# A change to a kernel

A Trainium2 kernel in Tile. Each change is traced through the code before it is run; then its result is given, and at the end why.

## The inputs

From the reference program:

~~~python
D_MODEL = 1024
BATCH = 1
SEQ = 1024
DEPTH = 1
A_HEADS = 8
A_HEAD_DIM = 64
A_WIDTH = A_HEADS * A_HEAD_DIM
IDX_HEADS = 16
IDX_DIM = 32
TOPK_MAX = 256
QBLK = 128
REL_BUCKETS = 32
REL_MAX_DIST = 128
G_HEADS = 4
G_DK = 64
G_DV = 128
G_KW = G_HEADS * G_DK
G_VW = G_HEADS * G_DV
G_RANK = 16
G_TAU = 16.0
G_CHUNK = 64
N_GROUPS = 4
EXPERTS_PER_GROUP = 8
N_EXPERTS = N_GROUPS * EXPERTS_PER_GROUP
EXPERT_TOP_K = 2
D_EXPERT = 256
DN_ALPHA = (2.0 * DEPTH) ** 0.25
DN_BETA = (8.0 * DEPTH) ** -0.25
LN_EPS = 1e-5
SPLIT_SIZES = (A_WIDTH, A_WIDTH, A_WIDTH, IDX_HEADS * IDX_DIM, IDX_DIM, IDX_HEADS,
               G_KW, G_KW, G_VW, G_VW, G_RANK, D_MODEL, D_MODEL)
VALUE_SEGMENTS = (2, 8)
SPLIT_OFFSETS = tuple(int(v) for v in np.cumsum(SPLIT_SIZES)[:-1])
D_IN_PROJ = int(sum(SPLIT_SIZES))
kernel_name = "hybrid_dsa_gla_hmoe_deepnorm_adaln"
~~~

The reference program's inputs, by name, type and shape:

~~~text
x: float32 [1, 1024, 1024]
c: float32 [1, 1024]
rel_bias: float32 [32, 8]
w_ada: float32 [1, 1024, 6144]
b_ada: float32 [1, 6144]
w_in: float32 [1, 1024, 5696]
gla_w_gate: float32 [1, 16, 256]
gla_b_gate: float32 [1, 256]
gla_norm_g: float32 [1, 512]
w_branch_a: float32 [1, 512, 1024]
w_branch_b: float32 [1, 512, 1024]
w_out: float32 [1, 1024, 1024]
ln1_g: float32 [1, 1024]
ln1_b: float32 [1, 1024]
w_router_group: float32 [1, 1024, 4]
b_router_group: float32 [1, 4]
w_router_expert: float32 [1, 1024, 32]
b_router_expert: float32 [1, 32]
w_exp_gate: float32 [1, 32, 1024, 256]
w_exp_up: float32 [1, 32, 1024, 256]
w_exp_down: float32 [1, 32, 256, 1024]
ln2_g: float32 [1, 1024]
ln2_b: float32 [1, 1024]
~~~

## The kernel

This version passes the check below. Parts that the changes do not touch are left out, as marked.

~~~python
import math
from contextlib import ExitStack
import numpy as np
import concourse.bass as bass
import concourse.tile as tile
from concourse import mybir
from concourse._compat import with_exitstack
F32 = mybir.dt.float32
F32R = mybir.dt.float32r
BF = mybir.dt.bfloat16
I32 = mybir.dt.int32
U32 = mybir.dt.uint32
AF = mybir.ActivationFunctionType
OP = mybir.AluOpType
AX = mybir.AxisListType
PSUM = bass.MemoryType.PSUM
DRAM = bass.MemoryType.DRAM
D = 1024
S = 1024
NT = S // 128
KT = D // 128
H = 8
DH = 64
IH = 16
GH = 4
NE = 32
DE = 256
NV = 48
NO = 16
NEG = -1.0e38
EBUF = 4
NX = 3
NG0 = 4
NG1 = 2
STK_K = 1.5
STK_W = 4.5
STK_M = 3.5
IDXF = 1.25
TKF = 1.03
TKO = 0.05
DVF = 1.2
GLD = 2.9
FDX = (0, 7)
FPS = (3, 5)
FX0 = 4
NPE = 2
NEW = 1
NEW2 = 1
RING = 4
NEY = 3
KL7 = 5
GTK = 4
GTV = (1, 3, 5, 7)
FET = {0: 2, 4: 2, 5: 3, 6: 1, 7: 2}
RANK = {"Q": 1.02, "R": -32.9, "E": 0.61, "N": -0.69, "T": 0.94, "C": -2.85, "A": 1.07, "H": -53.3, "L": -53.4,
        "D": 0.9, "B": 0.92, "Z": -24.1, "Wh": 0.31, "Oh": 0.29, "Ol": -58.7, "pair": -19.4, "M": 0.65, "aP": -29.1,
        "aX": 0.69, "aS": 1.54, "aU": -12.92, "ag": -39.18, "oD": 0.34, "oH": 2.78, "oL": -3.26, "ad": 0.16,
        "ah": 2.01, "al": -15.69}
SGP = (2, 4, 6)
SW0 = 7
STK_0 = 0.0
SF1 = 4
SWB = 6
FE1 = 0
FE0 = 3
EPS = 1e-5
ALPHA = 2.0 ** 0.25
TOPK = 256
BIG = -1.0e30
OFF_AQ, OFF_AK, OFF_AV, OFF_IQ, OFF_IK = 0, 512, 1024, 1536, 2048
OFF_GQ, OFF_GK, OFF_GV, OFF_GR, OFF_GLR = 2096, 2352, 2608, 3120, 3632
# ... lines 72 to 78 stand in the diff
    d = np.arange(384) - 128
    dist = np.maximum(d, 0)
    df = np.maximum(dist, 1).astype(np.float32)
    large = 16 + (np.log(df / np.float32(16)) / np.float32(math.log(8.0)) * np.float32(16)).astype(np.int32)
    b = np.where(dist < 16, dist, np.minimum(large, 31))
    oh = np.zeros((32, 384), np.float32)
    oh[b, np.arange(384)] = 1.0
    oh[31] -= 1.0
    return np.ascontiguousarray(oh[:, ::-1])
class Order:
    LATENCY, CHANGE = 0.12, 0.15
    def __init__(self, **room):
        self.room, self.todo, self.taken, self.given = room, {}, {r: {} for r in room}, {r: {} for r in room}
        self.before = ()
    def given_before(self, *names):
        self.before = names
    def add(self, name, engines, time, do, after=(), takes=(), gives=(), mode=None, lag=0.0):
        rank = RANK.get(name[0] if isinstance(name[0], str) else "pair", 0.0)
        self.todo[name] = (engines, time, do, after, takes, gives, mode, rank, lag)
    def start_of(self, name, free, done, mode):
        engines, time, _, after, takes, _, m, rank, _ = self.todo[name]
        if any(a not in done for a in after):
            return None
        at = 0.0
        for r in takes:
            n = len(self.taken[r])
            if n >= self.room[r]:
                if n - self.room[r] not in self.given[r]:
                    return None
                at = max(at, self.given[r][n - self.room[r]])
        best = None
        for e, t in zip(engines, time if isinstance(time, tuple) else (time,) * len(engines)):
            st = max([at, free.get(e, 0.0)] + [done[a][0] + (self.LATENCY if done[a][1] != e else 0.0) for a in after])
            st += self.CHANGE if m and m != mode else 0.0
            best = min(best or (st, e, t), (st, e, t), key=lambda x: x[0] + x[2])
        return (best[0] + rank, *best)
    def write(self):
        free, done, mode, out = {}, {n: (0.0, None) for n in self.before}, None, []
        while self.todo:
            found = {n: s for n in self.todo if (s := self.start_of(n, free, done, mode))}
            name = min(found, key=lambda n: found[n][0])
            _, st, e, t = found[name]
            _, _, do, _, takes, gives, m, _, lag = self.todo.pop(name)
            free[e] = st + t
            done[name] = st + t + lag, e
            mode = m or mode
            for r in takes:
                self.taken[r][name] = len(self.taken[r])
            for r, who in gives:
                self.given[r][self.taken[r][who]] = done[name][0] + self.LATENCY
            out.append((st, len(out), e, name, do))
        self.end = max(free.values())
        self.out = out = sorted(out, key=lambda x: x[:2])
        for _, _, e, _, do in out:
            do(e)
@with_exitstack
def block_kernel(ctx, tc, A, out, dbg=None, stop=99):
    nc = tc.nc
    dbg = dbg or {}
    ET = mybir.EngineType
    ALL = {ET.PE, ET.Activation, ET.DVE, ET.Pool}
    V, SC, PE, GP, SY = nc.vector, nc.scalar, nc.tensor, nc.gpsimd, nc.sync
    const = ctx.enter_context(tc.tile_pool(name="const", bufs=1))
    dram = ctx.enter_context(tc.tile_pool(name="dram", bufs=1, space=DRAM))
    small = ctx.enter_context(tc.tile_pool(name="small", bufs=4))
    jp = const.tile([128, 128], I32, name="jp")
    GP.iota(jp, pattern=[[1, 128]], base=0, channel_multiplier=-1)
    ident = const.tile([128, 128], F32, name="ident")
    V.tensor_scalar(ident, jp, 0.0, None, op0=OP.is_equal)
    cst = const.tile([128, 4], F32, name="cst")
    epsc, mhalf = cst[:, 0:2], cst[:, 2:4]
    V.memset(epsc, EPS)
    V.memset(mhalf, -0.5)
    def mm3(ps, ah, al, bh, bl, first, last):
        PE.matmul(ps, ah, bh, start=first, stop=False)
        PE.matmul(ps, ah, bl, start=False, stop=False)
        PE.matmul(ps, al, bh, start=False, stop=last)
    def rstd_of(mv, n, name):
        r = small.tile([128, n], F32, name=name)
# ... lines 158 to 174 left out
    def unit_load(cols):
        n = sum(c for _, c in cols)
# ... lines 177 to 198 left out
        ps = begun[key, half] = pool.tile([128, 512], F32, name="pj")[:m]
        sl = slice(half * 512, half * 512 + 512)
        for k in range(4):
            mm3(ps, w[0][:, k, :m], w[1][:, k, :m], hTh[k][:, sl], hTl[k][:, sl], k == 0, False)
    with tc.tile_pool(name="st0", bufs=1) as s0, tc.tile_pool(name="st0w", bufs=2) as s0w, \
            tc.tile_pool(name="st0p", bufs=1, space=PSUM) as pp, \
            tc.tile_pool(name="st0t", bufs=2, space=PSUM) as pt:
        cc = s0.tile([128, KT], F32, name="cc")
        SC.dma_start(cc, A["c"].rearrange("o (k p) -> p (o k)", p=128))
        bb0 = []
        for f in range(2):
            bb = s0.tile([128, 256], F32, name=f"bada{f}")
            for j in range(4):
                c0 = j // 2 * 1024 + f * 512 + j % 2 * 256
                SC.dma_start(bb[32 * j:32 * j + 32], A["b_ada"][0:1, c0:c0 + 256].to_broadcast([32, 256]))
            bb0.append(bb)
        sg = s0.tile([128, KT], F32, name="sg")
        SC.activation(sg, cc, AF.Sigmoid)
        V.tensor_tensor(cc, cc, sg, op=OP.mult)
        V.tensor_copy(crep, cc[:, :, None].to_broadcast([128, KT, 32]))
        xs = [s0.tile([128, D], F32, name=f"x{t}") for t in range(NT)]
        xT = [s0.tile([128, S], F32, name=f"xT{k}") for k in range(KT)]
        aps0 = [pp.tile([128, 256], F32, name=f"adaps{f}") for f in range(2)]
        ccol = s0.tile([128, 2, KT], F32, name="ccol")
# ... lines 223 to 225 left out
        def part(f, k):
            w = s0w.tile([128, 2, 512], F32, name="wada", bufs=SWB)
            SY.dma_start(w, A["w_ada"][0, k * 128:(k + 1) * 128, :2 * D].rearrange(
                "p (j f n) -> p j f n", j=2, f=2)[:, :, f])
            for j in range(4):
                PE.matmul(aps0[f][32 * j:32 * j + 32], crep[:, k, :],
# ... lines 232 to 238 left out
        def transposed(half, k):
            tp = pt.tile([128, 512], F32, name="tp")
            for q in range(4):
                PE.transpose(tp[:, q * 128:(q + 1) * 128], xs[half * 4 + q][:, k * 128:(k + 1) * 128], ident)
            SC.activation(xT[k][:, half * 512:half * 512 + 512], tp, AF.Copy)
        def columns(f):
            V.tensor_tensor(bb0[f], aps0[f], bb0[f], op=OP.add)
            cps = pt.tile([128, 512], F32, name="tp")[:, :256].rearrange("p (b j) -> p b j", b=2)
            for b in range(2):
                PE.transpose(cps[:, b, :], bb0[f][:, b * 128:(b + 1) * 128], ident)
# ... lines 249 to 324 left out
    dgate = dram.tile([2 * D, S], F32, name="dgate")
    dada = dram.tile([4, D], F32, name="dada")
    def feat_group(w, m0, m, half, key=None):
        ps = begun.pop((key, half), None)
# ... lines 329 to 331 left out
        sl = slice(half * 512, half * 512 + 512)
        for k in range(k0, KT):
            mm3(ps, w[0][:, k, m0:m0 + m], w[1][:, k, m0:m0 + m], hTh[k][:, sl], hTl[k][:, sl],
# ... lines 335 to 338 left out
        ps = pj.tile([128, 512], F32, name="pj")[:, :256]
        sl = slice(t * 128, t * 128 + 128)
# ... lines 341 to 370 left out
    def stack_work():
        raw = stack_load(diq[512:544], 32)
        yield STK_0
        for half in range(2):
            ps = ipp[0].tile([128, S], F32, name="ips")[:, :512].rearrange("p (t c) -> p t c", c=128)
            for q in range(4):
                t = half * 4 + q
                PE.transpose(ps[:, q, :64], c0T[:, t * 128:(t + 1) * 128], ident[:64, :64])
# ... lines 379 to 406 left out
    def idx_work():
        for h in range(IH):
            while (h, "s") not in written or now[0] < written[h, "s"] + 2.6:
                yield 0.6
            for i in range(NT):
                n = (i + 1) * 128
                ps = ipp[0].tile([128, S], F32, name="ips")[:, :n]
                for c in range(0, n, 512):
                    e = min(c + 512, n)
                    PE.matmul(ps[:, c:e], stacks[h][:, i * 128:(i + 1) * 128], iks[:, c:e], start=True, stop=True)
# ... lines 417 to 428 left out
    def topk_work():
# ... lines 430 to 435 left out
        for r in range(TOPK // 8):
            for two in zip(order_[::2], order_[1::2]):
                m8 = [small.tile([128, 8], F32, name="m8", bufs=8) for _ in two]
# ... lines 439 to 459 left out
    def open_gla():
# ... lines 461 to 468 left out
        SY.dma_start(gl["ng"], A["gla_norm_g"][0:1].to_broadcast([128, 512]))
# ... lines 470 to 492 left out
    def decays(p):
# ... lines 494 to 498 left out
        for half in range(2):
            sl = slice(half * 512, half * 512 + 512)
            ps = gl["p"].tile([128, 512], F32, name="gkp")
            PE.matmul(ps, wg[32:48, p * 128:(p + 1) * 128], c0T[32:48, sl], start=True, stop=True)
# ... lines 503 to 516 left out
        b3 = b_.rearrange("p (n c) -> p n c", c=64)
        dec = GL[p]["dec"] = gl1.tile([128, 16], F32, name="gdec")
        SC.activation(dec, b3[:, :, 63], AF.Exp, scale=1.0 / 16)
        SC.activation(e_, b_, AF.Exp, scale=1.0 / 16)
        GP.tensor_tensor(lg.rearrange("p (n c) -> p n c", c=64), b3[:, :, 63:64].to_broadcast([128, 16, 64]), b3,
# ... lines 522 to 548 left out
    def gla_work(p):
        g, gpp, glw, attT = GL[p], gl["p"], gl["w"], gl["attT"]
        def scores_(t):
            tk = slice(t * 128, t * 128 + 128)
            kp = gpp.tile([128, 512], F32, name="gkp")
            PE.transpose(kp[:, :128], g["kst"][:, tk], ident)
# ... lines 555 to 557 left out
            for s in range(2):
                r = slice(64 * s, 64 * s + 64)
                PE.matmul(ap[:, s], g["kst"][r, tk], g["qrel"][r, tk], start=True, stop=True)
            at = attT[t % 2]
            V.copy_predicated(at, gl["mi"][:, None, :].to_broadcast([128, 2, 128]), ap)
# ... lines 563 to 565 left out
        def chunk(t, c, op, kt):
# ... lines 567 to 569 left out
            if n < 15:
                up = gpp.tile([128, 128], F32, name="gup")
                for s in range(2):
                    PE.matmul(up[64 * s:64 * s + 64], kt[cr, 64 * s:64 * s + 64],
# ... lines 574 to 579 left out
            if n:
                for s in range(2):
                    r = slice(64 * s, 64 * s + 64)
                    PE.matmul(op[cr, s], g["qin"][r, tc_], g["S"][r], start=False, stop=True, skip_group_check=True)
# ... lines 584 to 606 left out
        def store(t, ob):
            tp = gpp.tile([128, 512], F32, name="gkp")
            for s in range(2):
                PE.transpose(tp[:, s * 128:(s + 1) * 128], ob[:, s], ident)
# ... lines 611 to 618 left out
        for t in range(NT):
            kt, at = nx
            op = gpp.tile([128, 2, 512], F32, name="gop")[:, :, :128]
            for s in range(2):
                PE.matmul(op[:, s], at[:, s], g["v"][:, t, s * 128:(s + 1) * 128], start=True, stop=(t == 0),
# ... lines 624 to 668 left out
    def rel_bias(tb):
        with tc.tile_pool(name="bset", bufs=1, side="right") as bs, tc.tile_pool(name="bpp", bufs=2, space=PSUM) as bp:
# ... lines 671 to 680 left out
            PE.matmul(bps[:H, :384], rb, oh, start=True, stop=True)
# ... lines 682 to 688 left out
            for h in range(0, H, 2):
                bps = bp.tile([128, 512], F32, name="bps")
                PE.matmul(bps, anti, hk[:, h:h + 2].rearrange("p a b -> p (a b)"), start=True, stop=True)
# ... lines 692 to 713 left out
    def units():
        yield lambda _, w: [iq_tile(w, m) for m in range(2)], 0, [(OFF_IQ, 256)]
        yield lambda _, w: [iq_tile(w, m) for m in range(2, 4)], 0, [(OFF_IQ + 256, 256)]
        for _ in range(NG0):
# ... lines 718 to 782 left out
    def masks(p, i):
        n = (i + 1) * 128
        f = max(0, n - 256)
        T_["mb", p, i] = [apw.tile([128, 256], F32, name="amb")[:, :n - f] for _ in range(2)]
        for s, mb in enumerate(T_["mb", p, i]):
            GP.tensor_tensor(mb, acc[i][:, f:], tb[:, 2 * p + s, 256 - (n - f):], op=OP.add)
    def logits_(p, i, c, e):
        (qh, ql), (kh, kl) = QK[p, "q"], QK[p, "k"]
        tk = slice(i * 128, i * 128 + 128)
        ps = T_["asp", p, i, c] = app.tile([128, 2, 512], F32, name="asp", bufs=2)
        for j, (q_, k_) in enumerate(((qh, kh), (ql, kh), (qh, kl))):
            for s in range(2):
                r = slice(64 * s, 64 * s + 64)
                PE.matmul(ps[:, s, :e - c], q_[r, tk], k_[r, c:e], start=(j == 0), stop=(j == 2))
# ... lines 797 to 799 left out
    def smallest(p, i, c, e):
        n = (i + 1) * 128
        f = max(0, n - 256)
        if c == 0:
            T_["P", p, i] = [apw.tile([128, S], F32, name="aP", bufs=8)[:, :n] for _ in range(2)]
            T_["mx", p, i] = [small.tile([128, 5], F32, name="amx", bufs=8) for _ in range(2)]
            T_["o", p, i] = 0
        o, ps = T_["o", p, i], T_.pop(("asp", p, i, c))
# ... lines 808 to 823 left out
    def turned(p, u, j):
        js = slice(j * 128, j * 128 + 128)
        tp = T_["tp", p, u, j] = app.tile([128, 2, 256], F32, name="atp", bufs=2)
        for s in range(2):
            if j < 2 * u + 1:
                PE.transpose(tp[:, s, :128], T_["P", p, 2 * u][s][:, js], ident)
            PE.transpose(tp[:, s, 128:], T_["P", p, 2 * u + 1][s][:, js], ident)
# ... lines 831 to 838 left out
    def weighted(p, u, j):
# ... lines 840 to 843 left out
        for s in range(2):
            h = 2 * p + s
            PE.matmul(o[64 * s:64 * s + 64, c0:], vc[:, j, h * 64:(h + 1) * 64], th[:, s, c0:],
# ... lines 847 to 850 left out
        sl = slice(u * 256, u * 256 + 256)
# ... lines 852 to 861 left out
    def ada_bias(g):
        bb_ = T_["bada", g] = aq1.tile([128, 512], F32, name=f"bada{g}", bufs=1)
        for j in range(4):
            c0 = g * 2048 + j * 512
            SY.dma_start(bb_[32 * j:32 * j + 32], A["b_ada"][0:1, c0:c0 + 512].to_broadcast([32, 512]))
# ... lines 867 to 869 left out
    def ada_step(g, k):
# ... lines 871 to 873 left out
        for j in range(4):
            PE.matmul(T_["ada", g][32 * j:32 * j + 32], crep[:, k, :], w[:, j * 512:(j + 1) * 512],
# ... lines 876 to 892 left out
    def a_gates(f, half):
        sl = slice(half * 512, half * 512 + 512)
        T_["ag", f, half] = [gp_.tile([128, 512], F32, name="gate") for _ in range(2)]
        for g, r in zip(T_["ag", f, half], (f * 128, D + f * 128)):
            SY.dma_start(g, dgate[r:r + 128, sl])
    def b_rows(i):
        return slice(D + i % 8 * 128, D + (i % 8 + 1) * 128), slice(i // 8 * 512, i // 8 * 512 + 512)
# ... lines 900 to 926 left out
    ACT, DVE, POOL, TE, DMA = ("ACT",), ("DVE",), ("POOL",), ("PE",), ("DMA",)
    prev_q, prev_r = None, []
    for p in range(4):
        for i in range(8):
# ... lines 931 to 946 left out
            od.add(("E", p, i), ACT, 2 * (0.49 + n * 0.83e-3), run(powers, p, i), [("R", p, i, c) for c, _ in cs])
# ... lines 948 to 972 left out
    for g in (1, 2):
        od.add(("Bd", g), DMA, 1.6, run(ada_bias, g), [("Dd", g, 3)], lag=2.0)
        for k in range(KT):
            od.add(("Dd", g, k), DMA, 3.0, run(ada_load, g, k), takes=["wada"], lag=2.0)
            od.add(("D", g, k), TE, 0.9, run(ada_step, g, k), [("Dd", g, k)] + ([("D", g, k - 1)] if k else []),
                   [] if k else ["adaps"], [("wada", ("Dd", g, k))], "d")
        od.add(("F", g), DVE, 0.69, run(ada_out, g), [("D", g, KT - 1), ("Bd", g)], gives=[("adaps", ("D", g, 0))])
# ... lines 980 to 1009 left out
    if "oa" in dbg:
        with tc.tile_pool(name="dbgp", bufs=2) as dp:
# ... lines 1012 to 1027 left out
    SY.dma_start(br[:, :4], A["b_router_group"][0:1].to_broadcast([128, 4]))
    SY.dma_start(br[:, 8:], A["b_router_expert"][0:1].to_broadcast([128, 32]))
    dx1 = dram.tile([S, D], F32, name="dx1")
    dh2 = dram.tile([S, D], F32, name="dh2")
    dy = dram.tile([2 * S, D], F32, name="dy")
# ... lines 1033 to 1035 left out
    mT0 = [[pg.tile([128, 4, 512], F32R, name="pg") for _ in range(2)] for _ in range(2)]
    mT1 = [pg.tile([128, 2, KT, 128], F32R, name="pg") for _ in range(4)]
    wos = ExitStack()
    wo = wos.enter_context(tc.tile_pool(name="wo", bufs=1, side="right"))
    woh, wol = ([wo.tile([128, KT, 256], F32R, name=f"w{n}{u}") for u in range(4)] for n in ("hi", "lo"))
    lws = ExitStack()
    lpp = lws.enter_context(tc.tile_pool(name="lpp", bufs=1, space=PSUM))
    sums = lpp.tile([128, 512], F32, name="sums")
    pos = sums[:, :(NT + 1) * NE].rearrange("p (t e) -> p t e", e=NE)
    pls = [sums[:, 320:360], sums[:, 384:424]]
    tps = lpp.tile([128, NE], F32, name="tps")
    gps = lpp.tile([128, NE], F32, name="gps")
    bw = ostk.enter_context(tc.tile_pool(name="bw", bufs=2))
    def a_product(f, half):
        sl = slice(half * 512, half * 512 + 512)
        ps = T_["ap", f, half] = lpp.tile([128, 512], F32, name="yps", bufs=5)
        for k in range(4):
            mm3(ps, T_["bh", 16 + f][:, k], T_["bl", 16 + f][:, k], oah[k][:, sl], oal[k][:, sl], k == 0, k == 3)
    def a_merge(f, half):
        ga, gb = T_["ag", f, half]
        V.tensor_tensor(ga, T_.pop(("ap", f, half)), ga, op=OP.mult)
        V.tensor_tensor(ga, ga, gb, op=OP.add)
    def a_parts(f, half):
        ga = T_["ag", f, half][0]
        if half == 0:
            return [(ga, mT0[0][f // 4][:, f % 4], mT0[1][f // 4][:, f % 4])]
        return [(ga[:, q * 128:(q + 1) * 128], mT1[q][:, 0, f], mT1[q][:, 1, f]) for q in range(4)]
    def a_high(f, half):
        for g_, mh, _ in a_parts(f, half):
            SC.activation(mh, g_, AF.Copy)
    def a_low(f, half):
        for g_, mh, ml in a_parts(f, half):
            V.tensor_tensor(ml, g_, mh.bitcast(F32), op=OP.subtract)
    def o_load(f):
        T_["ow", f] = bw.tile([128, KT, 128], F32, name="raw")
        SY.dma_start(T_["ow", f], A["w_out"][0][:, f * 128:(f + 1) * 128].rearrange("(k p) n -> p k n", p=128))
    def o_parts(f, i):
        u, cs, ks = f // 2, slice((f % 2) * 128, (f % 2) * 128 + 128), slice(i * 4, i * 4 + 4)
        return T_["ow", f][:, ks], woh[u][:, ks, cs], wol[u][:, ks, cs]
    def o_high(f, i):
        raw, hi, _ = o_parts(f, i)
        SC.activation(hi, raw, AF.Copy)
    def o_low(f, i, e):
        raw, hi, lo = o_parts(f, i)
        (V if e == "DVE" else GP).tensor_tensor(lo, raw, hi.bitcast(F32), op=OP.subtract)
    oa_ = Order(yps=5, wbr=2, wbw=2, ag=3, ow=2)
    oa_.taken["wbw"] = {("ah", 0): 0, ("ah", 1): 1}
    oa_.taken["ag"] = {("ag", 0, 0): 0}
    oa_.given_before(("al", 0), ("al", 1), ("ag", 0, 0))
    for f in range(8):
        if f > 1:
            a_weights(oa_, f)
        for half in range(2):
            n = (f, half)
            if f or half:
                oa_.add(("ag", *n), DMA, 1.6, run(a_gates, *n), (), ["ag"], lag=2.0)
            oa_.add(("aP", *n), TE, 2.76, run(a_product, *n), [("al", f)], ["yps"],
                    [("wbw", ("ah", f))] if half else [])
            oa_.add(("aX", *n), DVE, 1.5, run(a_merge, *n), [("aP", *n), ("ag", *n)], gives=[("yps", ("aP", *n))])
            oa_.add(("aS", *n), ACT, 0.92 if half else 0.63, run(a_high, *n), [("aX", *n)])
            oa_.add(("aU", *n), DVE, 0.95 if half else 0.75, run(a_low, *n), [("aS", *n)], gives=[("ag", ("ag", *n))])
        oa_.add(("oD", f), DMA, 1.6, run(o_load, f), (), ["ow"], lag=2.0)
        for i in range(2):
            oa_.add(("oH", f, i), ACT, 0.63, run(o_high, f, i), [("oD", f)])
            oa_.add(("oL", f, i), ("DVE", "POOL"), (0.75, 1.4), (lambda f, i: lambda e: o_low(f, i, e))(f, i),
                    [("oH", f, i)], gives=[("ow", ("oD", f))] if i else [])
    with tc.manual_schedule(engines=ALL):
        oa_.write()
    ostk.close()
    pe = ctx.enter_context(tc.tile_pool(name="pe", bufs=1))
    rtp = ctx.enter_context(tc.tile_pool(name="rt", bufs=1))
    upper = rtp.tile([128, 128], BF, name="upper")
    V.tensor_scalar(upper, jp, 0.0, None, op0=OP.is_gt)
    iota = jp.bitcast(F32)
    GP.iota(iota, pattern=[[1, 128]], base=0, channel_multiplier=0, allow_small_or_imprecise_dtypes=True)
    iog = rtp.tile([128, 4, 8], F32, name="iog")
    GP.iota(iog, pattern=[[1, 4], [0, 8]], base=0, channel_multiplier=0, allow_small_or_imprecise_dtypes=True)
    iog = iog.rearrange("p g e -> p (g e)")
    pid = rtp.tile([128, 2, NT], F32, name="pid")
# ... lines 1115 to 1120 stand in the diff
    Mb = rtp.tile([128, NT, NE], BF, name="Mb")
    run = rtp.tile([128, NT + 1, NE], BF, name="run")
    GP.memset(run[:, 0], 0.0)
    cnt = rtp.tile([128, NE], F32, name="cnt")
    sidx = rtp.tile([128, NV], I32, name="sidx")
    gidx = rtp.tile([128, NV], I32, name="gidx")
    gsl = rtp.tile([128, NV], F32, name="gsl")
    def slot_rows(tps, c0, n, pool):
        sf = pool.tile([128, NE], F32, name="sf")[:, :n]
        V.tensor_scalar(sf, tps, 0.0, 4096.0, op0=OP.is_equal, op1=OP.mult)
        V.scalar_tensor_tensor(sf, tps, -1.0, sf, op0=OP.add, op1=OP.add)
        gf = pool.tile([128, NE], F32, name="gf")[:, :n]
        V.tensor_scalar(gf, sf, float(S), float(-S), op0=OP.is_ge, op1=OP.mult)
        V.tensor_tensor(gidx[:, c0:c0 + n], gf, sf, op=OP.add)
        V.tensor_copy(sidx[:, c0:c0 + n], sf)
    rt = [{} for _ in range(NT)]
    def choose(t):
        r = rt[t]
        L = r["L"] = rtw.tile([128, 40], F32, name="rL", bufs=4)
        V.tensor_tensor(L, pls[t % 2], br, op=OP.add)
        g8 = r["g8"] = rtw.tile([128, 8], F32, name="rg8", bufs=4)
        V.max(g8, L[:, :8])
        gi = rtw.tile([128, 8], U32, name="rgi")
        V.max_index(gi, g8, L[:, :8])
        gid = rtw.tile([128, 1], F32, name="rgid")
        V.tensor_copy(gid, gi[:, 0:1])
        lm = rtw.tile([128, NE], F32, name="rlm")
        V.tensor_scalar(lm, iog, gid, NEG, op0=OP.not_equal, op1=OP.mult)
        V.tensor_tensor(lm, lm, L[:, 8:], op=OP.add)
        m8 = r["m8"] = rtw.tile([128, 8], F32, name="rm8", bufs=4)
        V.max(m8, lm)
        mi = rtw.tile([128, 8], U32, name="rmi")
        V.max_index(mi, m8, lm)
        V.tensor_copy(exf[:, :, t], mi[:, 0:2])
        M1 = rtw.tile([128, NE], BF, name="rM1")
        V.tensor_scalar(M1, iota[:, :NE], exf[:, 0, t:t + 1], None, op0=OP.is_equal)
        V.scalar_tensor_tensor(Mb[:, t], iota[:, :NE], exf[:, 1, t:t + 1], M1, op0=OP.is_equal, op1=OP.add)
    def weigh(t):
        L, g8, m8 = (rt[t].pop(n) for n in ("L", "g8", "m8"))
        ng_ = rtw.tile([128, 4], F32, name="rng")
        V.tensor_tensor(ng_[:, 0:1], m8[:, 1:2], m8[:, 0:1], op=OP.subtract)
        V.tensor_tensor(L[:, :4], L[:, :4], g8[:, 0:1].to_broadcast([128, 4]), op=OP.subtract)
        SC.activation(L[:, :4], L[:, :4], AF.Exp, accum_out=ng_[:, 1:2])
        SC.activation(ng_[:, 0:1], ng_[:, 0:1], AF.Exp)
        V.scalar_tensor_tensor(ng_[:, 2:3], ng_[:, 0:1], 1.0, ng_[:, 1:2], op0=OP.add, op1=OP.mult)
        V.reciprocal(gat[:, 0, t:t + 1], ng_[:, 2:3])
        V.tensor_tensor(gat[:, 1, t:t + 1], gat[:, 0, t:t + 1], ng_[:, 0:1], op=OP.mult)
    def place(t):
        PE.matmul(pos[:, t], upper, Mb[:, t], start=True, stop=False, skip_group_check=True)
        PE.matmul(pos[:, t], ones, run[:, t], start=False, stop=True, skip_group_check=True)
        V.tensor_tensor(run[:, t + 1], run[:, t], Mb[:, t], op=OP.add)
        rt[t].update(P=[], E=[])
        for j in range(2):
            E = rtw.tile([128, NE], F32R, name="rE", bufs=6)
            V.tensor_scalar(E, iota[:, :NE], exf[:, j, t:t + 1], pid[:, j, t:t + 1], op0=OP.is_equal, op1=OP.mult)
            rt[t]["E"].append(E)
        for j in range(2):
            scr = rtw.tile([128, NE], F32, name="rscr")
            V.scalar_tensor_tensor(scr, iota[:, :NE], exf[:, j, t:t + 1], pos[:, t], op0=OP.is_equal, op1=OP.mult,
                                   accum_out=psf[:, j, t:t + 1])
        for j in range(2):
            P = rtw.tile([128, 128], F32R, name="rP", bufs=8)
            V.tensor_scalar(P, iota, psf[:, j, t:t + 1], None, op0=OP.is_equal)
            rt[t]["P"].append(P)
    def slots(t):
        for j in range(2):
            PE.matmul(tps, rt[t]["P"][j], rt[t]["E"][j], start=(t == 0 and j == 0), stop=(t == NT - 1 and j == 1))
    def slot_weights(t):
        for j in range(2):
            E = rtw.tile([128, NE], F32, name="rEg", bufs=6)
            V.tensor_scalar(E, iota[:, :NE], exf[:, j, t:t + 1], gat[:, j, t:t + 1], op0=OP.is_equal, op1=OP.mult)
            PE.matmul(gps, rt[t]["P"][j].bitcast(F32), E, start=(t == 0 and j == 0), stop=(t == NT - 1 and j == 1))
    wg_, wu_, wd_ = A["w_exp_gate"][0], A["w_exp_up"][0], A["w_exp_down"][0]
    pages = [0, None, None]
    def page(pool=None):
        if pool is None:
            i = pages[0] % (NPE + 8 + NEW + NEW2)
            pool = pe if i < NPE else pg if i < NPE + 8 else pages[1] if i < NPE + 8 + NEW else pages[2]
# ... lines 1199 to 1213 left out
    def fetch_next(n):
        for _ in range(min(n, len(todo))):
# ... lines 1216 to 1221 left out
    def load_x(t):
        xt_[t] = lw.tile([128, D], F32, name="lx", bufs=4)
        SY.dma_start(xt_[t], A["x"][0, t * 128:(t + 1) * 128, :])
    prod, mvs = {}, {}
    def products(t, u, k0=0, k1=KT):
        half = u // 2
        if u % 2 == 0 and k0 == 0:
            prod[t, half] = lpp.tile([128, 512], F32, name="yps", bufs=5)
        ps = prod[t, half][:, (u % 2) * 256:(u % 2) * 256 + 256]
# ... lines 1231 to 1236 left out
    def residual(t, half):
        z, sl = xt_[t], slice(half * 512, half * 512 + 512)
# ... lines 1239 to 1244 left out
        if half:
            spread(t, "x1")
# ... lines 1247 to 1250 left out
    def second_stats(t):
# ... lines 1252 to 1255 left out
        spread(t, "x2")
    def keep(t, z, total=None):
        xa = lw.tile([128, D], F32, name="lxa", bufs=1)
# ... lines 1259 to 1265 left out
    def first_norm(t):
        scale_shift(t, "g1", "b1", OP.subtract)
# ... lines 1268 to 1270 left out
        SC.activation(q[:, 1:2], q[:, 0:1], AF.Copy, scale=-1.0 / (ALPHA * D))
        junk = lw.tile([128, D], BF, name="ljk", bufs=1)
        SC.activation(junk, z, AF.Square, bias=q[:, 1:2], accum_out=q[:, 2:3])
        GP.tensor_scalar(q[:, 2:3], q[:, 2:3], 1.0 / D, EPS, op0=OP.mult, op1=OP.add)
# ... lines 1275 to 1280 left out
    def fast_first(t):
        scale_shift(t, "g1", "b1", OP.subtract)
        second_stats(t)
    def fast_second(t):
        z = xt_[t]
        mv, r = mvs[t]
        h = xt_[t] = lw.tile([128, D], F32, name="lx", bufs=4)
# ... lines 1288 to 1294 left out
    def transposed(t):
        hT = hTs[t] = lw.tile([128, KT, 128], F32, name="lhT", bufs=1)
        for half in range(2):
            tp = lpp.tile([128, 512], F32, name="yps", bufs=5).rearrange("p (q t) -> p q t", q=4)
            for q in range(4):
                k = half * 4 + q
                PE.transpose(tp[:, q], xt_[t][:, k * 128:(k + 1) * 128], ident)
            SC.activation(hT[:, half * 4:half * 4 + 4], tp, AF.Copy)
        xt_.pop(t)
    def logits(t, k0=0, k1=KT):
        hT = hTs[t]
        if t == NT - 1 and k0 == 0:
            pls[t % 2] = lpp.tile([128, 512], F32, name="yps", bufs=5)[:, :40]
        for k in range(k0, k1):
            PE.matmul(pls[t % 2], hT[:, k], wr[:, k], start=(k == 0), stop=(k == KT - 1), skip_group_check=True)
    parts_ = []
    slot_ = [0]
    held = []
# ... lines 1313 to 1321 left out
                made += [tuple(x.rearrange("p (w k n) -> p k w n", w=2, k=2)[:, k] for x in (hi, lo)) for k in range(2)]
            else:
                src, h3, l3 = raw[:, c * 1024:(c + 1) * 1024], hi, lo
                made.append((hi, lo))
            SC.activation(h3, src, AF.Copy)
            args = l3, src, h3.bitcast(F32)
            if hold:
                held.append(args)
            else:
                V.tensor_tensor(*args, op=OP.subtract)
        return made
    def low_parts(n):
        for _ in range(min(n, len(held))):
            V.tensor_tensor(*held.pop(0), op=OP.subtract)
    def on(f, t, *a):
        if 0 <= t < NT:
            f(t, *a)
    load_x(0)
    load_x(1)
    for n, src in (("gt1", dada[0:1]), ("g1", A["ln1_g"][0:1]), ("b1", A["ln1_b"][0:1]), ("sc2", dada[2:3]), ("sh2", dada[1:2])):
        rows[n] = lr.tile([128, D], F32, name="row" + n)
        SY.dma_start(rows[n], src.to_broadcast([128, D]))
    W = {}
    ews = ExitStack()
    def gather_x(x, gi):
        GP.indirect_dma_start(out=x, out_offset=None, in_=dh2,
                              in_offset=bass.IndirectOffsetOnAxis(ap=gi, axis=0), bounds_check=S - 1, oob_is_err=False)
    order = ExitStack()
    order.enter_context(tc.manual_schedule(engines=ALL))
    for t in range(NT - 1):
        products(t, 0)
        on(residual, t - 1, 1)
        on(place, t - 3)
        on(first_norm, t - 1)
        products(t, 1)
        residual(t, 0)
        products(t, 2)
        on(transposed, t - 2)
        on(logits, t - 2)
        on(slots, t - 3)
        on(slot_weights, t - 3)
        on(second_norm, t - 1)
        products(t, 3)
        on(choose, t - 2)
        on(weigh, t - 2)
        if t + 2 < NT:
            load_x(t + 2)
        fetch_next(FET.get(t, 0))
    t = NT - 1
    products(t, 0)
    residual(t - 1, 1)
    first_norm(t - 1)
    place(t - 3)
    products(t, 1)
    transposed(t - 2)
    residual(t, 0)
    products(t, 2)
    logits(t - 2)
    second_norm(t - 1)
    choose(t - 2)
    weigh(t - 2)
    products(t, 3)
    slots(t - 3)
    slot_weights(t - 3)
    fetch_next(FET.get(t, 0))
    residual(t, 1)
    transposed(t - 1)
    logits(t - 1)
    wos.close()
    ew = ews.enter_context(tc.tile_pool(name="ew", bufs=1, side="right"))
    pages[1] = ew
    parts_.append(ew)
    fetch_next(NEW)
    es1 = ews.enter_context(tc.tile_pool(name="es1", bufs=1, side="right"))
    xg = [es1.tile([128, D], F32, name=f"xg{i}") for i in range(NX)]
    for a in xg:
        GP.memset(a, 0.0)
    fast_first(t)
# ... lines 1400 to 1405 stand in the diff
    choose(t - 1)
    logits(t, 0, KL7)
    place(t - 1)
    logits(t, KL7, KT)
    slots(t - 2)
    slots(t - 1)
# ... lines 1412 to 1417 stand in the diff
        gather_x(xg[i], gidx[:, i:i + 1])
    for i in range(2):
        weigh(t - 1 + i)
    for i in range(3):
        slot_weights(t - 2 + i)
    V.tensor_copy(gsl[:, :NE], gps)
    PE.matmul(pos[:, NT], ones, run[:, NT], start=True, stop=True, skip_group_check=True)
    V.tensor_copy(cnt, pos[:, NT])
    lws.close()
    es2 = ews.enter_context(tc.tile_pool(name="es2", bufs=1))
    parts_.append(ews.enter_context(tc.tile_pool(name="ew1", bufs=1, side="right")))
    if NEW2:
        pages[2] = ews.enter_context(tc.tile_pool(name="ew2", bufs=1, side="right"))
    def expert_x(xpool, pp, x):
        xh = xpool.tile([128, KT, 128], F32R, name="xh", bufs=1)
        xl = xpool.tile([128, KT, 128], F32R, name="xl", bufs=1)
        for half in range(2):
            tp = pp.tile([128, 4, 128], F32, name="etp", bufs=2)
            hs = slice(half * 4, half * 4 + 4)
            for q in range(4):
                k = half * 4 + q
                PE.transpose(tp[:, q], x[:, k::KT], ident)
            SC.activation(xh[:, hs], tp, AF.Copy)
            V.tensor_tensor(xl[:, hs], tp, xh[:, hs].bitcast(F32), op=OP.subtract)
            yield xh, xl
    def expert_up(pp, W, X):
        ph = pp.tile([128, 512], F32, name="eph", bufs=2)
        for k in range(KT):
            mm3(ph.rearrange("p (w n) -> p w n", w=2), X[0][:, k], X[1][:, k], *W[k // 4][k % 4], k == 0, k == KT - 1)
        return ph
    def expert_act(pool, ph, gcol):
        sg = pool.tile([128, 256], F32, name="esg", bufs=1)
        SC.activation(sg, ph[:, :256], AF.Silu)
        V.scalar_tensor_tensor(sg, sg, gcol, ph[:, 256:], op0=OP.mult, op1=OP.mult)
        return sg
    def expert_h(pool, pp, sg):
        tp = pp.tile([128, 2, 128], F32, name="ehp", bufs=1)
        for q in range(2):
            PE.transpose(tp[:, q], sg[:, q * 128:(q + 1) * 128], ident)
        hh = pool.tile([128, 2, 128], F32R, name="ehh", bufs=1)
        hl = pool.tile([128, 2, 128], F32R, name="ehl", bufs=1)
        SC.activation(hh, tp, AF.Copy)
        V.tensor_tensor(hl, tp, hh.bitcast(F32), op=OP.subtract)
        return hh, hl
    def expert_down(xpool, pp, W2, Hs):
        y = xpool.tile([128, D], F32, name="ey", bufs=NEY)
        for half in range(2):
            ps = pp.tile([128, 512], F32, name="eyp", bufs=2)
            cs = slice(half * 512, half * 512 + 512)
            for k in range(2):
                mm3(ps, Hs[0][:, k], Hs[1][:, k], *(x[:, cs] for x in W2[k]), k == 0, k == 1)
            SC.activation(y[:, cs], ps, AF.Copy)
        return y
    def scatter_y(y, si):
        return GP.indirect_dma_start(out=dy, out_offset=bass.IndirectOffsetOnAxis(ap=si, axis=0), in_=y, in_offset=None,
                                     bounds_check=2 * S - 1, oob_is_err=False)
    def load_xa(q):
        t = len(xa)
        a = page(pg).rearrange("p (t n) -> p t n", t=2)
        q.dma_start(a, dx1[t * 128:(t + 2) * 128].rearrange("(t p) n -> p t n", p=128))
        xa.extend([a[:, 0], a[:, 1]])
    blk = rtp.tile([1, 32], I32, name="blk")
    flat = wr.rearrange("p k n -> p (k n)")
    nb, onef, cb, ex_, scr = (flat[:, i * NE:(i + 1) * NE] for i in range(5))
    def count_blocks():
        V.tensor_scalar(nb, cnt, 128.0, None, op0=OP.is_gt)
        for j in range(2, NT):
            V.scalar_tensor_tensor(nb, cnt, 128.0 * j, nb, op0=OP.is_gt, op1=OP.add)
        V.memset(onef, 1.0)
        V.tensor_tensor_scan(cb, onef, nb, 0.0, op0=OP.mult, op1=OP.add)
        V.tensor_copy(blk[:, NO:NO + 1], cb[0:1, NE - 1:NE])
    def overflow_tables(bank):
        p7, vid, pi = (flat[:, 160 + i * 16:176 + i * 16].rearrange("p (j t) -> p j t", j=2) for i in range(3))
        pi = pi.bitcast(I32)
        bf = flat[0:1, 208:240]
        V.tensor_tensor(ex_, cb, nb, op=OP.subtract)
        be = bank[0:1].rearrange("p (o e) -> p o e", e=NE)
        V.tensor_tensor(be, cb[0:1, None, :].to_broadcast([1, NO, NE]), iota[0:1, :NO, None].to_broadcast([1, NO, NE]),
                        op=OP.is_le)
# ... lines 1497 to 1510 left out
        sums = bank[:, :2 * NO].rearrange("p (j o) -> p j o", j=2)
        for t in range(NT):
            for j in range(2):
                P = es2.tile([128, 128], F32, name="oP", bufs=1)
                V.tensor_scalar(P, iota, psf[:, j, t:t + 1], None, op0=OP.is_equal)
                E = es2.tile([128, 2, NO], F32, name="oE", bufs=1)
                for o_, w_ in ((0, pid), (1, gat)):
                    V.tensor_scalar(E[:, o_], iota[:, :NO], vid[:, j, t:t + 1], w_[:, j, t:t + 1],
                                    op0=OP.is_equal, op1=OP.mult)
                PE.matmul(sums, P, E, start=(t == 0 and j == 0), stop=(t == NT - 1 and j == 1))
        slot_rows(sums[:, 0], NE, NO, rtp)
        V.tensor_copy(gsl[:, NE:], sums[:, 1])
    with tc.tile_pool(name="ex", bufs=2) as ex, tc.tile_pool(name="epp", bufs=1, space=PSUM) as epp:
        prev = []
        for X in expert_x(ex, epp, xg[0]):
            low_parts(1)
        low_parts(2)
        gather_x(xg[0], gidx[:, NX:NX + 1])
        fetch_next(FE0)
        count_blocks()
        def down(e):
            return expert_down(ex, epp, W.pop((e, 2)), Hs)
        def scatter(y, e):
            sc_ = scatter_y(y, sidx[:, e:e + 1])
            for p_ in prev:
                tc.declare_no_dep(sc_.ins, p_.ins, reason="rows of other slots")
            prev.append(sc_)
        for e in range(NE):
            fetch_next(3)
            more = e + 1 < NE
            ph = expert_up(epp, (W.pop((e, 0)), W.pop((e, 1))), X)
            if more:
                for i in range(2):
                    W[e + 1, i] = split(raws.pop((e + 1, i)), i)
            sg = expert_act(es2, ph, gsl[:, e:e + 1])
            if more:
                *_, X = expert_x(ex, epp, xg[(e + 1) % NX])
                if e + 1 + NX < NE:
                    gather_x(xg[(e + 1) % NX], gidx[:, e + 1 + NX:e + 2 + NX])
            W[e, 2] = split(raws.pop((e, 2)), 2)
            sc_ = down(e - 1) if e > 0 else None
            Hs = expert_h(es2, epp, sg)
            if e > 0:
                scatter(sc_, e - 1)
            if e == NE - 4:
                xa = []
                for _ in range(FX0):
                    load_xa(SY)
                gb, gt2 = (page(pe).rearrange("p (t n) -> p t n", t=2) for _ in range(2))
                for j, src in enumerate(("ln2_g", "ln2_b")):
                    SY.dma_start(gb[:, j], A[src][0:1].to_broadcast([128, D]))
                gt2 = gt2[:, 0]
                SY.dma_start(gt2, dada[3:4].to_broadcast([128, D]))
        scatter(down(NE - 1), NE - 1)
    order.close()
    nblk = nc.values_load(blk[0:1, NO:NO + 1], min_val=0, max_val=NO - 1)
    with tc.If(nblk > 0):
        with tc.tile_pool(name="otp", bufs=1, space=PSUM) as otp:
            overflow_tables(otp.tile([128, 512], F32, name="osums"))
        with tc.For_i(0, nblk) as b:
            with tc.tile_pool(name="ow", bufs=1) as ow, tc.tile_pool(name="opp", bufs=1, space=PSUM) as opp:
                ve = nc.values_load(blk[0:1, bass.ds(b, 1)], min_val=0, max_val=NE - 1)
                Wo = [split(fetch(ve, i, pg), i) for i in range(3)]
                cols = wr[:, 7, :2].bitcast(I32)
                gc = wr[:, 7, 2:3]
                V.tensor_copy(cols[:, 0:1], gidx[:, bass.ds(b + NE, 1)])
                V.tensor_copy(cols[:, 1:2], sidx[:, bass.ds(b + NE, 1)])
                V.tensor_copy(gc, gsl[:, bass.ds(b + NE, 1)])
                gather_x(xg[0], cols[:, 0:1])
                *_, Xo = expert_x(ow, opp, xg[0])
                ph = expert_up(opp, Wo, Xo)
                scatter_y(expert_down(ow, opp, Wo[2], expert_h(es2, opp, expert_act(es2, ph, gc))), cols[:, 1:2])
    ews.close()
    with tc.tile_pool(name="fin", bufs=NT) as fp, tc.tile_pool(name="fpp", bufs=4, space=PSUM) as fpp:
        rr, r2s = [], []
        for t in range(NT):
            for rows_, o, n in ((rr, 0, NT), (r2s, S, NT)):
                rows_.append(fp.tile([128, D], F32, name=f"fr{o}", bufs=n))
                SY.dma_start(rows_[t], dy[o + t * 128:o + (t + 1) * 128])
        fs = {}
        st = fp.tile([128, 4, NT], F32, name="fst", bufs=1)
        s_, m_, q_, r_ = (st[:, i] for i in range(4))
        def summed(t, j, x, first):
            if first:
                fs[t, j] = fpp.tile([128, D], F32, name="fps")
            for half in range(2):
                sl = slice(half * 512, half * 512 + 512)
                PE.matmul(fs[t, j][:, sl], ident, x[:, sl], start=first, stop=not first)
        def added(t):
            V.tensor_tensor(rr[t], rr[t], r2s[t], op=OP.add)
        def gated(t):
            V.tensor_tensor(rr[t], fs.pop((t, 0)) if t in FPS else rr[t], gt2, op=OP.mult)
        def mean(t):
            r, c = rr[t], slice(t, t + 1)
            if t in FDX:
                V.scalar_tensor_tensor(r, r, 1.0, xa[t], op0=OP.mult, op1=OP.add, accum_out=s_[:, c])
            else:
                SC.activation(r, fs.pop((t, 1)), AF.Copy, accum_out=s_[:, c])
            SC.activation(m_[:, c], s_[:, c], AF.Copy, scale=-1.0 / D)
        def variance(t):
            c = slice(t, t + 1)
            junk = fp.tile([128, D], F32, name="fj", bufs=1)
            SC.activation(junk, rr[t], AF.Square, bias=m_[:, c], accum_out=q_[:, c])
            GP.tensor_scalar(q_[:, c], q_[:, c], 1.0 / D, EPS, op0=OP.mult, op1=OP.add)
            GP.tensor_tensor(r_[:, c], q_[:, c], mhalf[:, :1], op=OP.pow)
        def scale(t):
            V.scalar_tensor_tensor(rr[t], rr[t], m_[:, t:t + 1], gb[:, 0], op0=OP.add, op1=OP.mult)
        def shift(t):
            r = rr[t]
            n = D // 2 if t == NT - 1 else D
            for o in range(0, D, n):
                sl = slice(o, o + n)
                V.scalar_tensor_tensor(r[:, sl], r[:, sl], r_[:, t:t + 1], gb[:, 1, sl], op0=OP.mult, op1=OP.add)
                SY.dma_start(out[0, t * 128:(t + 1) * 128, sl], r[:, sl])
        does = {
            "a": lambda t: summed(t, 0, rr[t], True),
            "b": lambda t: summed(t, 0, r2s[t], False) if t in FPS else added(t),
# ... lines 1628 to 1633 stand in the diff
            for step in LAST.split():
                does[step[0]](int(step[1]))
    pgs.close()
def consts():
    return {"bucket_onehot": _bucket_onehot()}
_INS = ['x', 'c', 'rel_bias', 'w_ada', 'b_ada', 'w_in', 'gla_w_gate', 'gla_b_gate', 'gla_norm_g', 'w_branch_a',
        'w_branch_b', 'w_out', 'ln1_g', 'ln1_b', 'w_router_group', 'b_router_group', 'w_router_expert',
        'b_router_expert', 'w_exp_gate', 'w_exp_up', 'w_exp_down', 'ln2_g', 'ln2_b']
def kernel(**inputs):
    import concourse.bacc as _bacc
    import concourse.tile as _tile
    from concourse.bass_utils import run_bass_kernel_spmd as _run
    nc = _bacc.Bacc("TRN2", target_bir_lowering=False, num_devices=1)
    arrays, args = {}, {}
    for name in _INS:
        arrays[f"in_{name}_dram"] = np.ascontiguousarray(inputs[name])
    for name, a in consts().items():
        arrays[f"in_{name}_dram"] = a
    for name, a in arrays.items():
        args[name[3:-5]] = nc.dram_tensor(name, a.shape, mybir.dt.from_np(a.dtype), kind="ExternalInput").ap()
    out = nc.dram_tensor("out_0_dram", (1, S, D), F32, kind="ExternalOutput").ap()
    with _tile.TileContext(nc) as tc:
        block_kernel(tc, args, out)
    r = _run(nc, [arrays], core_ids=[0])
    return r.results[0]["out_0_dram"]
~~~

## The check

Each version is built for the chip and then run in the instruction-level simulator with its race detector on. The run must end, and the outputs must be finite and agree with the reference within bounds. A version can fail by a data race, a semaphore race, a deadlock, NaN or inf, wrong values, a read of memory that it has not written, or a refusal by the build. The simulator fills memory that was never written with NaN and refuses most reads of bytes that still belong to an earlier tile. Tile gives a tile its slot at its first write; tiles of one tag take their slots in the order in which the code first writes them, while other ready work may be reordered; a deadlock over slots is found when the kernel is built.

## Change 1, to the kernel above

~~~diff
--- before.py
+++ after.py
@@ -72,7 +72,7 @@
 OFF_GA, OFF_GB = 3648, 4672
 N_IN = 5696
 LAST = """
-x1 x2 x3 x4 b0 g0 m0 b1 v0 g1 s0 z1 b2 m1 o0 v1 a3 g2 s1 z2 b4 b3 m2 o1 v2 a5 g4 g3 z4 s2 z3 m4 b6
+x1 x2 x3 x4 w7 b0 g0 m0 b1 v0 g1 s0 z1 b2 m1 o0 v1 a3 g2 s1 z2 b4 b3 m2 o1 v2 a5 g4 g3 z4 s2 z3 m4 b6
 o2 v4 b5 g6 m3 x5 s4 v3 g5 x6 o4 z5 s3 b7 z6 m5 o3 v5 g7 m6 s5 v6 m7 o5 v7 s6 s7 o6 o7
 """
 def _bucket_onehot():
@@ -1115,6 +1115,9 @@
     GP.iota(pid, pattern=[[S, 2], [128, NT]], base=1, channel_multiplier=1, allow_small_or_imprecise_dtypes=True)
     ones = rtp.tile([128, 128], BF, name="ones")
     GP.memset(ones, 1.0)
+    def busy(ps, n):
+        for _ in range(n):
+            PE.matmul(ps, ones, ones[:, None, :].to_broadcast([128, 4, 128]), start=True, stop=True)
     gat = rtp.tile([128, 2, NT], F32, name="gat")
     exf = rtp.tile([128, 2, NT], F32, name="exf")
     psf = rtp.tile([128, 2, NT], F32, name="psf")
@@ -1400,6 +1403,7 @@
     W[0, 0] = split(raws.pop((0, 0)), 0, hold=True)
     z = fast_second(t)
     place(t - 2)
+    busy(lpp.tile([128, 512], F32, name="yps", bufs=5), 20)
     transposed(t)
     W[0, 1] = split(raws.pop((0, 1)), 1, hold=True)
     fetch_next(FE1)
@@ -1412,6 +1416,7 @@
     choose(t)
     place(t)
     slots(t)
+    busy(lpp.tile([128, 512], F32, name="yps", bufs=5), 10)
     keep(t, z)
     slot_rows(tps, 0, NE, rtp)
     for i in range(NX):
@@ -1628,6 +1633,7 @@
             "g": gated,
             "x": lambda t: summed(t, 1, xa[t], True),
             "z": lambda t: summed(t, 1, rr[t], False),
+            "w": lambda n: busy(fpp.tile([128, D], F32, name="fps")[:, :512], 4 * n),
             "m": mean, "v": variance, "s": scale, "o": shift,
         }
         with tc.manual_schedule(engines=ALL):
~~~

### Trace

1. The hunks in order.
 - `LAST` gains `w7` after `x1 x2 x3 x4`.
 - `busy(ps, n)` is defined after `ones`: n matmuls with bf16 `ones` as both operands, into `ps`.
 - `busy(..., 20)` on a new `yps` tile of `lpp` goes between `place(t - 2)` and `transposed(t)`.
 - `busy(..., 10)` on another `yps` tile goes after `slots(t)`.
 - `does` gains `"w"`, which takes a new `fps` tile of `fpp`, sliced to `[:, :512]`, and runs `4 * n` matmuls.

2. Operands of `busy`. The stationary operand `ones` is [128, 128] bf16 in SBUF. The moving operand is `ones[:, None, :].to_broadcast([128, 4, 128])`, 4 x 128 = 512 elements per partition with a step of 0 in the middle dim; dim 0 still steps one row. The output is 512 fp32 = 2048 bytes, exactly one bank, which meets the limit the Trainium skill's PSUM page sets for one matmul. The output is [128, 512] and the moving operand [128, 4, 128]. Element counts agree, but elsewhere the ranks are matched, as in `ph.rearrange("p (w n) -> p w n", w=2)`. Whether the builder compares shapes or only counts is not shown; this stays a small open risk of refusal.

3. Who writes `ones` first? `GP.memset(ones, 1.0)` stands directly before `def busy`. The pool `rtp` is entered through `ctx`, so `ones` is alive at the end of the kernel as well. The name `busy` is local to `block_kernel` and reached by the later lambda. Each matmul has `start=True`, so it overwrites; nothing accumulates and no value reaches an output.

4. PSUM of `lpp`: `sums`, `tps` and `gps` take one bank each and `yps` five, 8 banks in all. The new tiles reuse the tag, so there is no growth. Could `start=True` clear bits of an open group in `tps` or `gps`? It clears the bits of the 2 KiB bank it writes, and the `yps` tile has its own bank. Those groups are in other banks, so they are untouched.

5. Slots at the first `busy`. By then `transposed(t - 1)` and `logits(t - 1)` have been issued. The `prod` tiles end with the residuals, `residual(t, 1)` being the last. All readers of the earlier `yps` tiles precede `busy` in the code, so its slot can be freed by work that does not need `busy`. After the 20 matmuls, the tile has no later accessor. `transposed(t)` then takes two slots and `logits(t, 0, KL7)` one for `pls[1]`.

6. Slots at the second `busy`. Of the five, only `pls[1]` might still be read, by `choose(t)`, which comes before it. `weigh` uses `L`, an SBUF copy. The tile can be had with no wait on later PE work. Both `lpp` additions close by program order.

7. Slots at `w7`. The pool is `tc.tile_pool(name="fpp", bufs=4, space=PSUM)` and a tile is `[128, D]` F32 = 4096 bytes, 2 banks; four slots use all 8 banks. Steps in order:
 - `x1`: `summed(1, 1, xa[1], True)` creates `fs[1, 1]`, slot 0.
 - `x2`: `fs[2, 1]`, slot 1.
 - `x3`: `fs[3, 1]`, slot 2.
 - `x4`: `fs[4, 1]`, slot 3.
 - `w7`: a fifth `fps` tile, 28 matmuls. Its first write needs one of these four slots released.
 The slice `[:, :512]` does not shrink the slot, since the tile is created full width.

8. Can any of the four be released first? `fs[1, 1]` is next written by `z1`, `summed(1, 1, rr[1], False)`, on PE, and read by `m1`, `SC.activation(r, fs.pop((t, 1)), AF.Copy, ...)`. In `LAST` both stand behind `w7`: `w7 b0 g0 m0 b1 v0 g1 s0 z1 b2 m1`. The other three are later still: `m2`, `m3`, `m4`, behind `z2`, `z3`, `z4`. A release waits for all accessors of the tile.

9. Could `z1` run ahead of `w7`? The loop over `LAST` is inside `with tc.manual_schedule(engines=ALL)`, and `ALL` contains `ET.PE`. PE work is therefore held in code order: x1..x4, w7, z1. The cycle is: `w7` waits for slot 0, slot 0 for `m1`, `m1` for `z1`, and `z1` stands behind `w7` on PE.

10. Does the unchanged sequence avoid this? There the fifth `fps` tile is that of `a3`, which follows `z1` and `m1`, so slot 0 is free by then. `b0`, `b1` and `b2` are `added` on DVE (`FPS = (3, 5)`) and take no tile. The old order has exactly four tiles live, and `w7` adds one with none to spare.

11. Weighing. The `lpp` additions are sound. The `w7` tile asks for a fifth slot out of four while all holders need later PE work, certain if the manual order holds PE as written. The shape mismatch in `busy` is a lesser doubt. The forecast is a deadlock over slots, found at build.

Verdict before the run: it deadlocks (chance of passing: 5 in 100).

### Result

The version deadlocked.

~~~text
DeadlockException: Deadlock detected!
Tile fps_14595 (needed by I-14596, InstMatmult from kernel.py::1120) is waiting for a slot of tag 'fps' (without tag= or offset=, a tile's tag is its name) of pool 'fpp' (bufs=4); all of that tag's slots are held by fps_14583, fps_14586, fps_14589, fps_14592.
If the tiles on a line above must be live at the same time, raise bufs= for their tag or give some of them another tag.
  line 1661, in kernel: with _tile.TileContext(nc) as tc:
~~~

## Trying a fix

Steps 7 to 9 found this fault: fps_14595, written by matmul I-14596 in `busy`, is the tile of `w7`. The four holders, fps_14583 to fps_14592, are those of `x1` to `x4`, which fill `bufs=4` and wait for PE work behind `w7`.

~~~diff
--- before.py
+++ after.py
@@ -73,5 +73,5 @@
 N_IN = 5696
 LAST = """
-x1 x2 x3 x4 w7 b0 g0 m0 b1 v0 g1 s0 z1 b2 m1 o0 v1 a3 g2 s1 z2 b4 b3 m2 o1 v2 a5 g4 g3 z4 s2 z3 m4 b6
+x1 x2 x3 w7 x4 b0 g0 m0 b1 v0 g1 s0 z1 b2 m1 o0 v1 a3 g2 s1 z2 b4 b3 m2 o1 v2 a5 g4 g3 z4 s2 z3 m4 b6
 o2 v4 b5 g6 m3 x5 s4 v3 g5 x6 o4 z5 s3 b7 z6 m5 o3 v5 g7 m6 s5 v6 m7 o5 v7 s6 s7 o6 o7
 """
~~~

With `w7` before `x4`, it takes the fourth slot, and its 28 matmuls are that tile's only accessors. `x4` then waits only for earlier PE work, and `a3` still follows `m1`, as in the passing kernel. PSUM stays at 8 banks. The message names a built matmul of `busy`, so the shape doubt of step 2 is nearly gone. The remaining risk is a simulator complaint that the build had hidden, which weighs little. Chance of passing: 93 in 100.

The patched version passed the check.

The run confirms that with `w7` ahead of `x4` the build orders everything and the check passes; the patched version was not run on a chip. The patch cures the fault. It keeps all 28 filler matmuls but gives up their place between `x4` and `z1`. Any place in `LAST` ahead of `x4` should do. The forecast's "`x4` then waits only for earlier PE work" holds for the slot; `x4` also reads `xa[4]`, which a DMA loads.

## Why change 1 failed

The deciding rule is the message's: a new tile cannot be written while every slot of its tag is held. The order in which holders are freed comes from `LAST` under `tc.manual_schedule(engines=ALL)`. Before the change `x1 x2 x3 x4` already filled the pool, and what protected them was that `z1` and `m1` stand ahead of `a3`, the next request.

On a chip. The build stops while the instructions are being ordered, so no program exists and nothing reaches a chip.

The trace in hindsight. The forecast of a deadlock at build was right, and steps 7 to 9 decided it. Step 10's recount also holds: `a3` comes after `m1` in the old order.

The doubt of step 2, a [128, 512] output against a [128, 4, 128] operand, is settled: the patched version keeps `busy` and its operands, and passes. The `yps` additions of steps 4 to 6 also stand unchanged in it, though no run tested them alone. Step 9 took the fixed order under `manual_schedule` from its name and arguments; the results agree with it.

To carry over. When filler work in a manually ordered stretch takes a tile of a shared tag, count the tiles of that tag live at that point against `bufs`, and find whether the last accessor of any holder is ordered before the new first write.
